# A change to a kernel

A Trainium2 kernel in Tile. Each change is traced through the code before it is run; then its result is given, and at the end why.

## The inputs

From the reference program:

~~~python
D_MODEL = 1024
BATCH = 1
SEQ = 512
DEPTH = 1
D_MIX = D_MODEL
ATT_HEADS = 8
ATT_KV_HEADS = 2
ATT_HEAD_DIM = 64
WINDOW = 128
ATT_BLOCK = 128
GLA_HEADS = 4
GLA_DK = 64
GLA_DV = 128
GLA_GATE_RANK = 16
GLA_TAU = 16.0
GLA_CHUNK = 64
PEER_HEADS = 8
PEER_QDIM = 256
N_KEYS = 128
N_EXPERTS = N_KEYS * N_KEYS
PEER_TOPK = 16
PEER_BLOCK = 128
NORM_EPS = 1e-6
ATT_Q_W = ATT_HEADS * ATT_HEAD_DIM
ATT_KV_W = ATT_KV_HEADS * ATT_HEAD_DIM
GLA_QK_W = GLA_HEADS * GLA_DK
GLA_V_W = GLA_HEADS * GLA_DV
IN_SIZES = (ATT_Q_W, ATT_KV_W, ATT_KV_W, GLA_QK_W, GLA_QK_W, GLA_V_W, GLA_V_W, GLA_GATE_RANK)
IN_WIDTH = sum(IN_SIZES)
kernel_name = "hymba_swa_sink_gla_peer_adaln"
_drawn_inputs = setup_inputs
def setup_inputs(seed: int = 0) -> dict:
    key = jax.random.key(seed)
    ks = jax.random.split(key, 20)
    f32 = jnp.float32
    nrm = lambda k, shape, s: jax.random.normal(k, shape, f32) * s
    L = DEPTH
    return {
        "x": nrm(ks[0], (BATCH, SEQ, D_MODEL), 1.0),
        "c": nrm(ks[1], (BATCH, D_MODEL), 1.0),
        "w_ada": nrm(ks[2], (L, D_MODEL, 6 * D_MODEL), 0.5 * D_MODEL ** -0.5),
        "b_ada": nrm(ks[3], (L, 6 * D_MODEL), 0.02),
        "norm1_w": 1.0 + nrm(ks[4], (L, D_MODEL), 0.02),
        "w_in": nrm(ks[5], (L, D_MODEL, IN_WIDTH), D_MODEL ** -0.5),
        "attn_sinks": nrm(ks[6], (L, ATT_HEADS), 0.5),
        "gla_gate_up": nrm(ks[7], (L, GLA_GATE_RANK, GLA_QK_W), GLA_GATE_RANK ** -0.5),
        "gla_gate_bias": nrm(ks[8], (L, GLA_QK_W), 0.1),
        "gla_norm_w": 1.0 + nrm(ks[9], (L, GLA_DV), 0.02),
        "w_out": nrm(ks[10], (L, D_MIX, D_MODEL), D_MIX ** -0.5),
        "norm2_w": 1.0 + nrm(ks[11], (L, D_MODEL), 0.02),
        "peer_wq": nrm(ks[12], (L, D_MODEL, PEER_HEADS * PEER_QDIM), D_MODEL ** -0.5),
        "peer_subkeys": nrm(ks[13], (L, PEER_HEADS, 2, N_KEYS, PEER_QDIM // 2), (PEER_QDIM // 2) ** -0.5),
        "peer_u": nrm(ks[14], (L, N_EXPERTS, D_MODEL), D_MODEL ** -0.5),
        "peer_v": nrm(ks[15], (L, N_EXPERTS, D_MODEL), (PEER_HEADS * PEER_TOPK) ** -0.5),
        "final_norm_w": 1.0 + nrm(ks[16], (D_MODEL,), 0.02),
    }
def setup_inputs(seed=0):
    import zlib
    import numpy as np
    out = dict(_drawn_inputs(seed))
    spreads = {}
    factors = {'b_ada': 3.9,
     'norm1_w': 8.0,
     'attn_sinks': 180.879,
     'gla_gate_bias': 8.0,
     'gla_norm_w': 8.0,
     'norm2_w': 8.0,
     'peer_wq': 3.964,
     'peer_subkeys': 3.954,
     'peer_u': 4.394,
     'peer_v': 3.926,
     'final_norm_w': 24.939}
    for name, (base, spread) in spreads.items():
        noise = np.random.default_rng([zlib.crc32(name.encode()), seed]).standard_normal(out[name].shape)
        drawn = base * np.exp(spread * noise) if base else spread * noise
        out[name] = __import__('jax').numpy.asarray(drawn.astype(out[name].dtype))
    for name, factor in factors.items():
        out[name] = (out[name] * factor).astype(out[name].dtype)
    return out
~~~

## The kernel

This version passes the check below. Parts that the changes do not touch are left out, as marked.

~~~python
from contextlib import ExitStack, nullcontext
import concourse.bass as bass
import concourse.tile as tile
from concourse import mybir
from concourse._compat import with_exitstack
F32 = mybir.dt.float32
FR = mybir.dt.float32r
BF = mybir.dt.bfloat16
I32 = mybir.dt.int32
U32 = mybir.dt.uint32
AF = mybir.ActivationFunctionType
OP = mybir.AluOpType
AX = mybir.AxisListType
PSUM = bass.MemoryType.PSUM
P = 128
D = 1024
KD = 8
NT = 4
T = 512
# ... lines 20 to 23 left out
NL = 7
DENSE = (0, 1, 2)
# ... lines 26 to 40 left out
def peer_block_kernel(ctx: ExitStack, tc: tile.TileContext, a: dict, out: bass.AP):
    nc = tc.nc
    cp = ctx.enter_context(tc.tile_pool(name="cp", bufs=1, side="left"))
# ... lines 44 to 48 left out
    def raw(shape, name):
        return st.tile(shape, F32, tag="raw", bufs=3, name=name)
    def hilo(src, shape, name, lo_eng):
        pool, bufs = ring["hl"]
        hi = pool.tile(shape, FR, tag="hi", bufs=bufs, name=name + "h")
        lo = pool.tile(shape, FR, tag="lo", bufs=bufs, name=name + "l")
        nc.scalar.activation(hi, src, AF.Copy)
        lo_eng.tensor_tensor(lo, src, hi, OP.subtract)
        return hi, lo
    def mm3(acc, lh, ll, rh, rl, start, stop):
        nc.tensor.matmul(acc, lh, rh, start=start, stop=False)
        nc.tensor.matmul(acc, lh, rl, start=False, stop=False)
        return nc.tensor.matmul(acc, ll, rh, start=False, stop=stop)
    def bcast_load(t, src, n):
        return nc.sync.dma_start(t, bass.AP(tensor=src.tensor, offset=src.offset, ap=[[0, P], [1, n]]))
    def rstd_of(pool, ss, n, w, name, eng=None):
# ... lines 65 to 68 left out
        eng.tensor_scalar(m, ss, 1.0 / n, EPS, op0=OP.mult, op1=OP.add)
# ... lines 70 to 73 left out
        eng.tensor_scalar(t, t, -0.5, 1.5, op0=OP.mult, op1=OP.add)
# ... lines 75 to 81 left out
    iop = cp.tile([P, P], I32, name="iop")
    nc.gpsimd.iota(iop, pattern=[[1, P]], base=0, channel_multiplier=-1)
    ident = cp.tile([P, P], F32, name="ident")
    nc.vector.tensor_scalar(ident, iop, 0.0, None, op0=OP.is_equal)
    ion = cp.tile([P, P], F32, name="ion")
    nc.gpsimd.iota(ion, pattern=[[1, P]], base=0, channel_multiplier=0, allow_small_or_imprecise_dtypes=True)
    iob = cp.tile([P, 16], BF, name="iob")
    nc.vector.tensor_copy(iob, ion[:, :16])
    ones = cp.tile([P, P], F32, name="ones")
    nc.vector.memset(ones, 1.0)
# ... lines 92 to 95 left out
    scs = cp.tile([P, KD], F32, name="scs")
    x1d = dr.tile([NT, P, D], F32, name="x1d")
# ... lines 98 to 101 left out
    def bank(name, tag="m"):
        return banks["pool"].tile([P, 512], F32, tag=tag, bufs=BUFS[tag], name=name)
# ... lines 104 to 108 left out
    frG = frG_s.enter_context(tc.tile_pool(name="frG", bufs=1, side="right"))
    frT = frT_s.enter_context(tc.tile_pool(name="frT", bufs=1, side="right"))
    frA = frA_s.enter_context(tc.tile_pool(name="frA", bufs=1, side="right"))
    ring["hl"] = (frA, 3)
    qT = frT.tile([P, 4, T], F32, name="qT")
    kT = frT.tile([P, T], F32, name="kT")
    vN = frT.tile([P, NT, P], F32, name="vN")
    gate1b = frG.tile([P, D], F32, name="gate1b")
    la, gq, gk = [], [], []
    for i in range(2):
        for nm, lst in (("la", la), ("gq", gq), ("gk", gk)):
            lst.append(frG.tile([P, 2, 2, P], F32, tag="blk", bufs=6, name=f"{nm}{i}"))
    gv = [frG.tile([P, 512], F32, tag="gv", bufs=NT, name=f"gv{n}") for n in range(NT)]
    Eg = frG.tile([P, NL + 2, 512], F32, tag="Eg", bufs=1, name="Eg")
    gg = [Eg[:, n, :] for n in range(NT)]
    mixA = [frG.tile([P, 4, P], F32, tag="mixA", bufs=NT + 1, name=f"mixA{n}") for n in range(NT)]
    xn = list(zip(gv, gg))
    for n in range(NT):
        for q in range(2):
            nc.sync.dma_start(xn[n][q], a["x"][n * P:(n + 1) * P, q * 512:(q + 1) * 512])
    glrT = frA.tile([16, T], F32, name="glrT")
    gup = frA.tile([16, 256], F32, name="gup")
    am = frT.tile([P, 256], BF, name="am")
    nc.vector.memset(am, 0.0)
    identb = frT.tile([P, P], BF, name="identb")
    nc.vector.tensor_copy(identb, ident)
    nc.gpsimd.affine_select(am[:, :P], am[:, :P], pattern=[[1, P]], compare_op=OP.is_gt, fill=NEG,
# ... lines 136 to 159 stand in the diff
    S = [frG.tile([P, 2, P], F32, name=f"S{j}") for j in range(2)]
# ... lines 161 to 167 stand in the diff
        nc.scalar.activation(scs, cT, AF.Exp, scale=-1.0)
# ... lines 169 to 185 stand in the diff
            for q in range(2):
                qs = slice(q * 512, (q + 1) * 512)
                pb = pbank(f"gb{v}{q}")
                nc.tensor.matmul(pb, ones, acc[:, qs], start=True, stop=True)
                nc.vector.tensor_tensor(dst[:, qs], ba[:, qs], pb, OP.add)
        else:
            pb = bank(f"mt{v}") if pb is None else pb
            for i in range(KD):
                nc.tensor.matmul(pb[:, i:i + 1], acc[:, i * P:(i + 1) * P], ones[:, 0:1], start=True, stop=True)
            nc.vector.tensor_tensor(modT[:, v * 8:v * 8 + 8], pb[:, 0:8], badaT[:, v * 8:v * 8 + 8], OP.add)
            if v == 4:
                nc.vector.scalar_tensor_tensor(aT[:, 1, :], modT[:, v * 8:v * 8 + 8], 1.0, n2T, op0=OP.add, op1=OP.mult)
    hTh = frA.tile([P, KD, T], FR, name="hTh")
    hTl = frA.tile([P, KD, T], FR, name="hTl")
    wg = frA.tile([P, KD, 16], F32, name="wg")
    wgh = frA.tile([P, KD, 16], FR, name="wgh")
    wgl = frA.tile([P, KD, 16], FR, name="wgl")
    mtb = bank("mt")
    wraw = {}
    def fetch(src, g, w, name):
        wraw[name, g] = raw([P, KD, w], f"{name}{g}")
        nc.sync.dma_start(wraw[name, g], src)
    homes = ([qT[:, k, :] for k in range(4)] + [t.rearrange("p a b -> p (a b)") for t in mixA],
             [t.rearrange("p n j t -> p (n j t)") for i in range(2) for t in (la[i], gq[i], gk[i])]
             + [kT, vN.rearrange("p n t -> p (n t)")])
    def quarter_load(q):
        ws = homes[q % 2]
        if q % 2 == 0:
            for k in (0, 2):
                nc.sync.dma_start(qT[:, k:k + 2, :], a["w_mod"][q, :, k:k + 2, :])
        for k in range(0 if q % 2 else 4, KD):
            nc.sync.dma_start(ws[k], a["w_mod"][q, :, k, :])
    sums = {}
    def quarter_sum(q, ks):
        if q not in sums:
            sums[q] = frA.tile([P, D], F32, tag="m4", bufs=2, name=f"macc{q}")[:, :512]
        acc, ws = sums[q], homes[q % 2]
        for k in ks:
            if k == 0:
                nc.vector.tensor_scalar(acc, ws[k], scs[:, k:k + 1], None, op0=OP.mult)
            else:
                nc.vector.scalar_tensor_tensor(acc, ws[k], scs[:, k:k + 1], acc, op0=OP.mult, op1=OP.add)
    def quarter_columns(q):
        acc = sums.pop(q)
        for v in (1, 0):
            for i in range(2):
                o, e = v * 8 + 2 * q + i, v * 256 + i * P
                nc.tensor.matmul(mtb[:, o:o + 1], acc[:, e:e + P], ones[:, 0:1], start=True, stop=True)
    def quarter_rows(q):
        two = lambda t: t[:, 0:16].rearrange("p (v e) -> p v e", v=2)[:, :, 2 * q:2 * q + 2]
        nc.vector.tensor_tensor(two(modT), two(mtb), two(badaT), OP.add)
        nc.vector.scalar_tensor_tensor(aT[:, 0, 2 * q:2 * q + 2], modT[:, 8 + 2 * q:10 + 2 * q], 1.0,
                                       n1T[:, 2 * q:2 * q + 2], op0=OP.add, op1=OP.mult)
    dg = Eg[:, 6, :].rearrange("p (n t) -> p n t", n=NT)
    xts, h32s, rs, sss = {}, {}, [], []
    def square(n, q):
        if n % 2 == 0 and q == 0:
            sss.append(frA.tile([P, 2, 2], F32, tag="ss", bufs=2, name=f"ssa{n}"))
        nc.scalar.activation(Eg[:, 4 + q, :], xn[n][q], AF.Square, accum_out=sss[-1][:, n % 2, q:q + 1])
    def roots(eng):
        s = sss[-1]
        eng.tensor_tensor(s[:, :, 0], s[:, :, 0], s[:, :, 1], OP.add)
        rs.append(rstd_of(frA, s[:, :, 0], float(D), 2, f"ra{len(rs)}", eng))
    def xt_part(q, ns):
        if q not in xts:
            xts[q] = bank2(f"xt{q}")
        for i in range(2):
            e = (2 * q + i) % 4 * P
            for n in ns:
                nc.tensor.matmul(xts[q][:, i, n * P:(n + 1) * P], xn[n][q // 2][:, e:e + P], dg[:, n, :],
                                 start=True, stop=True)
    def h_row(k):
        src = xts[k // 2][:, k % 2, :]
        h32s[k] = frA.tile([P, T], F32, tag="h32", bufs=4, name=f"h32_{k}")
        for d in (hTh[:, k, :], h32s[k]):
            nc.scalar.activation(d, src, AF.Identity, bias=modT[:, k:k + 1], scale=aT[:, 0, k:k + 1])
        if k % 2:
            xts.pop(k // 2)
    def h_low(k):
        nc.vector.tensor_tensor(hTl[:, k, :], h32s.pop(k), hTh[:, k, :], OP.subtract)
# ... lines 266 to 276 stand in the diff
        ks = slice(4 * s, 4 * s + 4)
        nc.sync.dma_start(wraw["wi", g][:, ks, :], a["w_in"][g][:, ks, :])
    def first_products(k, accs):
        ops = []
        for g, s, p in accs:
            if g is None:
                ops.append((p, wgh[:, k, :], wgl[:, k, :]))
            else:
                h, l = w34[g, k // 4]
                ops.append((p, h[:, k % 4, s * P:(s + 1) * P], l[:, k % 4, s * P:(s + 1) * P]))
        jobs = [(p, h, hTh, k == 0, False) for p, h, l in ops]
        jobs[1:1] = [(ops[0][0], ops[0][2], hTh, False, False)]
        jobs += [(p, h, hTl, False, i == 0 and k == KD - 1) for i, (p, h, l) in enumerate(ops)]
        jobs += [(p, l, hTh, False, k == KD - 1) for p, h, l in ops[1:]]
        return [(lambda p=p, w=w, r=r, s=s, e=e: nc.tensor.matmul(p, w, r[:, k, :], start=s, stop=e))
                for p, w, r, s, e in jobs]
    def run(jobs):
        for j in jobs:
            j()
    with tc.manual_schedule(engines={mybir.EngineType.PE, mybir.EngineType.Activation, mybir.EngineType.DVE,
                                     mybir.EngineType.SP, mybir.EngineType.Pool}):
        quarter_load(0)
# ... lines 299 to 305 stand in the diff
            square(n, q)
        roots(nc.vector)
        for n in range(2):
            nc.vector.tensor_scalar(dg[:, n, :], ident, rs[0][:, n:n + 1], None, op0=OP.mult)
        for n, q in ((2, 0), (2, 1), (3, 0), (3, 1)):
            square(n, q)
        xt_part(0, (0, 1))
        roots(nc.gpsimd)
        for n in range(2, NT):
            nc.scalar.activation(dg[:, n, :], ident, AF.Copy, scale=rs[1][:, n - 2:n - 1])
# ... lines 316 to 328 stand in the diff
        A, B3, B4 = (None, 0, pg), [(3, s, p3[s]) for s in range(2)], [(4, s, p4[s]) for s in range(2)]
        quarter_columns(0)
        for q in range(4):
            k0, k1 = 2 * q, 2 * q + 1
# ... lines 333 to 391 stand in the diff
            fetch(src, g, w, name)
        r = wraw.pop((name, g))
        parts = []
        for s in range(2):
            parts.append(hilo(r[:, 4 * s:4 * s + 4, :], [P, 4, w], f"{name}{g}_{s}", engs[s]))
        return lambda k: (parts[k // 4][0][:, k % 4, :], parts[k // 4][1][:, k % 4, :])
    def evict(pt, dest, scale):
        if isinstance(dest, list):
            for i, d in enumerate(dest):
                nc.scalar.activation(d, pt[:, i * 256:(i + 1) * 256].rearrange("p (n t) -> p n t", n=2), AF.Copy,
                                     scale=scale)
        else:
            nc.scalar.activation(dest, pt, AF.Copy, scale=scale)
    def proj_T(g, dests, new_bank=pbank, scale=1.0):
        w = load_group(a["w_in"][g], g, 256, "wi", (nc.vector, nc.vector))
        for s in range(2):
# ... lines 408 to 413 left out
    def proj_N(g, dst, col):
        w = load_group(a["w_in"][g], g, 256, "wi", (nc.vector, nc.vector))
        for n in range(0, NT, 2):
            pt = pbank(f"pn{g}{n}").rearrange("p (a b) -> p a b", a=2)
            for s in range(2):
# ... lines 419 to 422 left out
                nc.scalar.activation(dst[n + s][:, col:col + 256], pt[:, s, :], AF.Copy)
    def decays():
        nc.scalar.activation(glrT, pg, AF.Copy)
        for j in range(2):
            pz = bank(f"pz{j}")
            nc.tensor.matmul(pz, gup[:, j * P:(j + 1) * P], glrT, start=True, stop=True)
            z = frA.tile([P, T], F32, tag="h32", bufs=4, name=f"z{j}")
            e = frA.tile([P, T], F32, tag="h32", bufs=4, name=f"e{j}")
# ... lines 431 to 434 left out
            for i in range(2):
                tsl = slice(i * 256, (i + 1) * 256)
                two = lambda t: t[:, tsl].rearrange("p (n t) -> p n t", n=2)
                nc.vector.scalar_tensor_tensor(la[i][:, :, j, :], two(z), 0.0, two(e), op0=OP.min, op1=OP.subtract)
    def attention(n):
        W = P if n == 0 else 256
        nh = W // P
        k0 = max(n - 1, 0) * P
        mask = am[:, 256 - W:]
        po = bank(f"po{n}", "po")
        for jj in range(2):
            sS = frT.tile([P, 4, W], F32, tag="sS", bufs=2, name=f"sS{n}{jj}")
            hs = slice(4 * jj, 4 * jj + 4)
            pa = [bank(f"sc{n}{jj}{s}").rearrange("p (j w) -> p j w", j=2) for s in range(2)]
            for s in range(2):
                nc.tensor.matmul(pa[s][:, :, :W], identb, mask[:, None, :].to_broadcast([P, 2, W]),
                                 start=True, stop=False)
            for j in range(2):
                for s in range(2):
                    r = slice(s * 64, s * 64 + 64)
                    nc.tensor.matmul(pa[s][:, j, :W], qT[r, 2 * jj + j, n * P:(n + 1) * P], kT[r, k0:k0 + W],
                                     start=False, stop=(j == 1))
            mx = frT.tile([P, 4], F32, tag="mx", bufs=2, name=f"mx{n}{jj}")
            nmx = frT.tile([P, 4], F32, tag="nmx", bufs=2, name=f"nmx{n}{jj}")
            Z = frT.tile([P, 4], F32, tag="Z", bufs=2, name=f"Z{n}{jj}")
            es = frT.tile([P, 4], F32, tag="es", bufs=2, name=f"es{n}{jj}")
            for s in range(2):
                nc.vector.tensor_reduce(mx[:, 2 * s:2 * s + 2], pa[s][:, :, :W], axis=AX.X, op=OP.max)
            nc.vector.tensor_tensor(mx, mx, sink[:, hs], OP.max)
            nc.vector.tensor_scalar(nmx, mx, -1.0, None, op0=OP.mult)
            for h in range(4):
                nc.scalar.activation(sS[:, h, :], pa[h // 2][:, h % 2, :W], AF.Exp, bias=nmx[:, h:h + 1], accum_out=Z[:, h:h + 1])
            nc.vector.tensor_tensor(es, sink[:, hs], mx, OP.subtract)
            nc.scalar.activation(es, es, AF.Exp)
            nc.vector.tensor_tensor(Z, Z, es, OP.add)
            nc.vector.reciprocal(Z, Z)
            for h in range(4):
                nc.vector.tensor_scalar(sS[:, h, :], sS[:, h, :], Z[:, h:h + 1], None, op0=OP.mult)
            per = 4 // nh
            for hp in range(0, 4, per):
                heads = (0, 2, 1, 3)[hp:hp + per]
                PT = frT.tile([P, per, nh, P], F32, tag="PT", bufs=2, name=f"PT{n}{jj}{hp}")
                pt = bank(f"pt{n}{jj}{hp}", "pt").rearrange("p (a b c) -> p a b c", a=per, b=nh)
                for i, h in enumerate(heads):
                    for b in range(nh):
                        nc.tensor.transpose(pt[:, i, b, :], sS[:, h, b * P:(b + 1) * P], ident)
                nc.scalar.activation(PT, pt, AF.Copy)
                for i0 in range(0, per, 2):
                    for b in range(nh):
                        for i in (i0, i0 + 1):
                            s, j = divmod(heads[i], 2)
# ... lines 486 to 488 left out
        nc.scalar.activation(mixA[n].rearrange("p a b -> p (a b)"), po, AF.Copy)
    def gla_prep(i):
        flat = lambda t: t.rearrange("p n j t -> p (n j t)")
        q, k = flat(gq[i]), flat(gk[i])
        b = frG.tile([P, 512], F32, tag="b", bufs=1, name=f"b{i}")
        for n in range(2):
            c2 = slice(n * 256, (n + 1) * 256)
            nc.vector.tensor_tensor_scan(b[:, c2], sm, flat(la[i])[:, c2], 0.0, op0=OP.mult, op1=OP.add)
        E = Eg
        grp = lambda t, w: t.rearrange("p (g w) -> p g w", w=w)
        for L in range(NL):
            m = 64 >> L
            bv = grp(b, 2 * m)
            nc.vector.tensor_tensor(grp(E[:, L, :], 2 * m), bv, bv[:, :, m - 1:m].to_broadcast([P, 256 // m, 2 * m]),
                                    OP.subtract)
        bv = grp(b, P)
        nc.vector.tensor_tensor(grp(E[:, NL, :], P), bv, bv[:, :, P - 1:P].to_broadcast([P, 4, P]), OP.subtract)
        nc.scalar.activation(E[:, :NL, :], E[:, :NL, :], AF.Abs)
        nc.scalar.activation(E[:, :NL + 1, :], E[:, :NL + 1, :], AF.Exp, scale=-1.0 / TAU)
        nc.scalar.activation(E[:, NL + 1, :], b, AF.Exp, scale=1.0 / TAU)
        for L in range(NL):
            m = 64 >> L
            ev = grp(E[:, L, :], 2 * m)
            nc.vector.tensor_tensor(ev[:, :, m:], ev[:, :, m:], grp(q, 2 * m)[:, :, m:], OP.mult)
            nc.vector.tensor_tensor(ev[:, :, :m], ev[:, :, :m], grp(k, 2 * m)[:, :, :m], OP.mult)
        kl = frG.tile([P, 512], F32, tag="kl", bufs=2, name=f"kl{i}")
        qe = frG.tile([P, 512], F32, tag="qe", bufs=2, name=f"qe{i}")
        el = frG.tile([P, 4], F32, tag="el", bufs=2, name=f"el{i}")
# ... lines 517 to 566 stand in the diff
            gsl = slice(h * P, (h + 1) * P)
            if n > 0:
                nc.tensor.matmul(go[:, gsl], qe[:, off + j * P:off + (j + 1) * P], S[j][:, s, :], start=True, stop=False)
            nc.tensor.matmul(go[:, gsl], at[:, 2 * s + j], gv[n][:, gsl], start=(n == 0), stop=True)
        if n < NT - 1:
            pk = bank(f"pk{n}", "pt")
            for j in range(2):
                nc.tensor.transpose(pk[:, j * P:(j + 1) * P], kl[:, off + j * P:off + (j + 1) * P], ident)
            kn = frG.tile([P, 256], F32, tag="kn", bufs=1, name=f"kn{n}")
            nc.scalar.activation(kn, pk[:, :256], AF.Copy)
            pS = bank(f"pS{n}", "pt")
            for h in range(4):
                j, s = divmod(h, 2)
                nc.tensor.matmul(pS[s * 64:s * 64 + 64, j * P:(j + 1) * P], kn[:, h * 64:(h + 1) * 64],
                                 gv[n][:, h * P:(h + 1) * P], start=True, stop=True)
            for h in range(4):
                j, s = divmod(h, 2)
                r = slice(s * 64, s * 64 + 64)
                nc.vector.scalar_tensor_tensor(S[j][r, s, :], S[j][r, s, :], el[r, n % 2 * 2 + j:n % 2 * 2 + j + 1],
                                               pS[r, j * P:(j + 1) * P], op0=OP.mult, op1=OP.add)
        sq = frG.tile([P, P], F32, tag="gsq", bufs=1, name=f"gsq{n}")
        ss = frG.tile([P, 4], F32, tag="gss", bufs=2, name=f"gss{n}")
        for h in range(4):
            nc.scalar.activation(sq, go[:, h * P:(h + 1) * P], AF.Square, accum_out=ss[:, h:h + 1])
        r4 = rstd_of(frG, ss, float(P), 4, f"gr{n}")
        for h in range(4):
            gsl = slice(h * P, (h + 1) * P)
# ... lines 594 to 600 left out
    def gla_gate(n):
# ... lines 602 to 605 left out
            nc.tensor.transpose(pt[:, h * P:(h + 1) * P], gv[n][:, h * P:(h + 1) * P], ident)
        gh = frG.tile([P, 512], FR, tag="gv", bufs=NT, name=f"gh{n}")
        gl = frG.tile([P, 512], FR, tag=("kl", "qe")[n % 2], bufs=2, name=f"gl{n}")
        nc.scalar.activation(gh, pt, AF.Copy)
        nc.vector.tensor_tensor(gl, pt, gh, OP.subtract)
        al = frG.tile([P, 4, P], FR, tag="mixA", bufs=NT + 1, name=f"al{n}")
        ah = frG.tile([P, 4, P], FR, tag="blk", bufs=6, name=f"ah{n}")
        nc.scalar.activation(ah, mixA[n], AF.Copy)
        nc.vector.tensor_tensor(al, mixA[n], ah, OP.subtract)
        mixd[n] = ([ah[:, k, :] for k in range(4)] + [gh[:, k * P:(k + 1) * P] for k in range(4)],
                   [al[:, k, :] for k in range(4)] + [gl[:, k * P:(k + 1) * P] for k in range(4)])
    mixd, ungated = {}, []
    for s in range(2):
        evict(p3[s], [t[:, :, s, :] for t in gq], 0.125)
    del p3
    decays()
# ... lines 622 to 627 stand in the diff
    vT = frA.tile([P, T], F32, tag="h32", bufs=4, name="vT")
    proj_T(2, (kT, vT))
    pv = bank("pv")
    for n in range(NT):
        nc.tensor.transpose(pv[:, n * P:(n + 1) * P], vT[:, n * P:(n + 1) * P], ident)
    nc.scalar.activation(vN.rearrange("p a b -> p (a b)"), pv, AF.Copy)
    gla_scores(0)
    attention(0)
# ... lines 636 to 654 stand in the diff
    for t in gg:
        g3 = t.rearrange("p (a b) -> p a b", b=P)
        nc.vector.tensor_tensor(g3, g3, gnw[:, None, :].to_broadcast([P, 4, P]), OP.mult)
    gla_state(2, True)
    gla_state(3, True)
    frA_s.close()
    frT_s.close()
    frW_s = ExitStack()
    frW = frW_s.enter_context(tc.tile_pool(name="frW", bufs=1, side="right", reuse_waits="tile"))
    h2p = ctx.enter_context(tc.tile_pool(name="h2p", bufs=1, side="left", reuse_waits="tile"))
    h2Th = h2p.tile([P, KD, T], FR, name="h2Th")
    h2Tl = h2p.tile([P, KD, T], FR, name="h2Tl")
    h2n = h2p.tile([P, D], F32, name="h2n")
    ix_u = h2p.tile([P, P], I32, name="ix_u")
    ix_v = h2p.tile([P, P], I32, name="ix_v")
    gg_g = h2p.tile([P, P], F32, name="gg_g")
    hl = ctx.enter_context(tc.tile_pool(name="hl", bufs=1, side="left", reuse_waits="tile"))
    ring["hl"] = (hl, 4)
    def mixers(n0):
        pair = (n0, n0 + 1)
        x1s = []
        for n in pair:
            x1s.append(frW.tile([P, D], F32, tag="x1", bufs=4, name=f"x1_{n}"))
            nc.sync.dma_start(x1s[-1], a["x"][n * P:(n + 1) * P, :])
        for q in range(2):
            qs = slice(q * 512, (q + 1) * 512)
            pw = [bank(f"pw{n}{q}") for n in pair]
            for k4 in range(0, KD, 4):
                wo = raw([P, 4, 512], f"wo{n0}{q}{k4}")
                nc.sync.dma_start(wo, a["w_out"][:, k4:k4 + 4, qs])
                for j in range(0, 4, 2):
                    oh, ol = hilo(wo[:, j:j + 2, :], [P, 2, 512], f"wo{n0}{q}{k4}{j}", nc.vector)
                    for k in (k4 + j, k4 + j + 1):
                        for i, n in enumerate(pair):
                            mm3(pw[i], mixd[n][0][k], mixd[n][1][k], oh[:, k % 2, :], ol[:, k % 2, :], k == 0,
                                k == KD - 1)
            for i, n in enumerate(pair):
                mg = frW.tile([P, 512], F32, tag="mg", bufs=2, name=f"mg{n}{q}")
                nc.vector.tensor_tensor(mg, pw[i], gate1b[:, qs], OP.mult)
                nc.vector.tensor_tensor(x1s[i][:, qs], x1s[i][:, qs], mg, OP.add)
        for i, n in enumerate(pair):
            second_norm(n, x1s[i])
    def second_norm(n, x1):
        xn2 = frW.tile([P, D], F32, tag="xn2", bufs=2, name=f"xn2_{n}")
# ... lines 699 to 701 left out
        r = rstd_of(frW, ss, float(D), 1, f"rb{n}")
        nc.vector.tensor_scalar(xn2, x1, r, None, op0=OP.mult)
        if n == 0:
            h32 = frW.tile([P, KD, P], F32, name="h2_0")
        else:
            if n == 1:
                second_norm.h32 = frG.tile([P, NL + 2, 512], F32, tag="Eg", bufs=1, name="h2_123")
            h32 = second_norm.h32[:, 2 * n - 2:2 * n, :].rearrange("p a (b c) -> p (a b) c", c=P)
        for half in range(2):
            if half == 0 and n % 2 == 0:
                second_norm.two = bank2(f"x2t{n}")
            pt = second_norm.two[:, half] if n % 2 == 0 else bank(f"x2t{n}{half}", ("pt", "po")[half])
# ... lines 714 to 717 left out
            for i in range(4):
                k = 4 * half + i
                if i % 2:
                    nc.vector.tensor_scalar(h32[:, k, :], pt[:, i, :], aT[:, 1, k:k + 1], modT[:, 24 + k:25 + k],
                                            op0=OP.mult, op1=OP.add)
                else:
                    nc.scalar.activation(h32[:, k, :], pt[:, i, :], AF.Identity, bias=modT[:, 24 + k:25 + k],
                                         scale=aT[:, 1, k:k + 1])
        nc.scalar.activation(h2Th[:, :, n * P:(n + 1) * P], h32, AF.Copy)
        nc.vector.tensor_tensor(h2Tl[:, :, n * P:(n + 1) * P], h32, h2Th[:, :, n * P:(n + 1) * P], OP.subtract)
        if n == GB:
            two = bank2("h2n")
            for half in range(2):
                pb = two[:, half]
                for i in range(4):
                    nc.tensor.transpose(pb[:, i * P:(i + 1) * P], h32[:, 4 * half + i, :], ident)
                nc.scalar.activation(h2n[:, half * 512:(half + 1) * 512], pb, AF.Copy)
    gsp = dr.tile([P // 4, 2, P, 2, TU], F32, name="gsp")
    ges, last_gelu = {}, {}
    def u_load(c):
        u_part.raw[c % 2] = raw([P, 2, KD, P], f"u{c}")
        nc.sync.dma_start(u_part.raw[c % 2], a["uT"][c // 4 + (c % 2) * (P // 4)])
# ... lines 740 to 752 left out
    def u_part(c, lo_eng=None, after=None):
# ... lines 754 to 756 left out
        with tc.issue_after(gelus[-4].ins) if len(gelus) > 3 and lo_eng is None else nullcontext():
            uh, ul = hilo(u_part.raw[c % 2][:, j], [P, KD, P], f"uc{c}", lo_eng or nc.vector)
        with tc.issue_after(after.ins) if after is not None else nullcontext():
# ... lines 760 to 764 left out
    u_part.raw = {}
# ... lines 766 to 770 left out
    def candidates(n, h0, nh):
# ... lines 772 to 774 left out
        nc.gpsimd.tensor_tensor(cas[:, :, 0:16], v2, v1[:, :, 0:1].to_broadcast([P, nh, 16]), OP.add)
        nc.gpsimd.tensor_tensor(cas[:, :, 16:72].rearrange("p h (r c) -> p h r c", c=8),
                                v1[:, :, 1:8, None].to_broadcast([P, nh, 7, 8]),
                                v2[:, :, None, 0:8].to_broadcast([P, nh, 7, 8]), OP.add)
        nc.gpsimd.tensor_tensor(cas[:, :, 72:80], v1[:, :, 8:16], v2[:, :, 0:1].to_broadcast([P, nh, 8]), OP.add)
        bv, bp = BV[n], BP[n]
        for i in range(nh):
            h = h0 + i
            ca = cas[:, i, :]
            cb = CB[h % 2]
            nc.vector.max(bv[:, h, 0:8], ca)
            nc.vector.max_index(bp[:, h, 0:8], bv[:, h, 0:8], ca)
            nc.vector.match_replace(cb, bv[:, h, 0:8], ca, FMIN)
            nc.vector.max(bv[:, h, 8:16], cb)
            nc.vector.max_index(bp[:, h, 8:16], bv[:, h, 8:16], cb)
    def wq_head(h):
# ... lines 791 to 794 left out
        pq = [pbank(f"pq{h}{s}") if h == 0 else bank(f"pq{h}{s}", "m" if h % 2 == 0 else ("pt", "po")[s]) for s in range(2)]
        width = T // 2 if h < 2 else T
        for t0 in range(0, T, width):
            ts = slice(t0, t0 + width)
            for s in range(2):
# ... lines 800 to 803 left out
                nc.scalar.activation(qh[:, s, ts], pq[s][:, ts], AF.Copy)
        two = bank2(f"pss{h}")
        for n0 in range(0, NT, 2):
            pt = two[:, n0 // 2].rearrange("p (a b c) -> p a b c", a=2, b=2)
# ... lines 808 to 812 left out
            nc.scalar.activation(sc, pt, AF.Copy)
# ... lines 814 to 829 left out
    heads = {}
    def route_heads():
        g = rt.tile([P, NT, 16, 8], F32, name="g")
        kb = rt.tile([P, 2, NT, 16, 8], BF, name="kb")
        zz = rt.tile([P, NT, 8], F32, name="zz")
        tmp = rt.tile([P, 4, NT, 16, 8], F32, tag="gs", bufs=2, name="rtmp")
        pf, rf, k2 = tmp[:, 0], tmp[:, 1], tmp[:, 2]
        pr, k1 = tmp[:, 3].bitcast(U32), tmp[:, 3]
        bv = BVa[:, 0].rearrange("p n h k -> p n k h")
        bp = BVa[:, 1].bitcast(U32).rearrange("p n h k -> p n k h")
        nc.vector.tensor_tensor(g, bv, bv[:, :, 0:1].to_broadcast([P, NT, 16, 8]), OP.subtract)
# ... lines 841 to 846 left out
        nc.vector.tensor_scalar(k1, rf, -1.0, 0.0, op0=OP.add, op1=OP.max)
# ... lines 848 to 860 left out
        heads["ti"] = tib = rt.tile([P, NT, 2, 16, 8], BF, name="tib")
# ... lines 862 to 867 left out
        I = rt.tile([P, 2, P], F32, tag="I", bufs=3, name=f"I{n}")
# ... lines 869 to 900 left out
    CG = 8
# ... lines 902 to 905 left out
    def gate_transposes(n):
# ... lines 907 to 915 left out
        pair = lambda v: v.rearrange("p (g r) -> p g r", r=2)
# ... lines 917 to 920 left out
    def gate_parts(n):
        gp3, pt, r = trs[n][1:]
        pair = lambda v: v.rearrange("p (g r) -> p g r", r=2)
# ... lines 924 to 927 left out
    def gate_rest(n):
        gp3, pt, r = trs[n][1:]
        pair = lambda v: v.rearrange("p (g r) -> p g r", r=2)
# ... lines 931 to 1089 left out
    def weigh():
        while waiting:
            sl = waiting.pop(0)
# ... lines 1093 to 1124 left out
    rt = rt_s.enter_context(tc.tile_pool(name="rt", bufs=1, side="right", reuse_waits="tile"))
# ... lines 1126 to 1140 left out
    CB = [msc[:, 768 + i * 80:768 + (i + 1) * 80] for i in range(2)]
# ... lines 1142 to 1235 left out
    pacc = ctx.enter_context(tc.tile_pool(name="pacc", bufs=1, space=PSUM, side="right", reuse_waits="tile"))
    acc = [pacc.tile([P, 512], F32, name=f"acc{i}") for i in range(2 * len(DENSE))]
# ... lines 1238 to 1303 left out
    def loads(i):
        at = lambda x, n: step[x] <= i + n
# ... lines 1306 to 1326 left out
    hl, bufs = ring["hl"]
# ... lines 1328 to 1331 left out
    def prep(i, extra=()):
# ... lines 1333 to 1338 left out
        else:
            src = vraw.pop(c)
            h, l = halves([P, D], f"vc{c}")
            A = gates_r[c // CG][:, :, c % CG, :]
# ... lines 1343 to 1399 left out
        nc.scalar.activation(half(w, q), half(w, q), AF.Copy, scale=fin[n][4])
# ... lines 1401 to 1412 left out
    def gate2_sums():
        assert all(f is gather_v for f, s in gathers[gather_to.n:])
        for q in range(2):
            pb = pbank(f"g2b{q}")
# ... lines 1417 to 1470 left out
    w2 = spare("w2")
# ... lines 1472 to 1492 left out
    nc.vector.tensor_scalar(half(w2, 1), half(w2, 1), fin[n2][4], None, op0=OP.mult)
    store(n2, 1, w2)
def layouts(inp):
# ... lines 1496 to 1501 left out
    wa = g["w_ada"][0]
# ... lines 1503 to 1512 left out
    heads = np.arange(512).reshape(8, 64)
# ... lines 1514 to 1547 left out
~~~

## The check

Each version is built for the chip and then run in the instruction-level simulator with its race detector on. The run must end, and the outputs must be finite and agree with the reference within bounds. A version can fail by a data race, a semaphore race, a deadlock, NaN or inf, wrong values, a read of memory that it has not written, or a refusal by the build. The simulator fills memory that was never written with NaN and refuses most reads of bytes that still belong to an earlier tile. Tile gives a tile its slot at its first write; tiles of one tag take their slots in the order in which the code first writes them, while other ready work may be reordered; a deadlock over slots is found when the kernel is built.

## Change 1, to the kernel above

~~~diff
--- before.py
+++ after.py
@@ -136,24 +136,28 @@
                             base=0, channel_multiplier=-1)
     nc.gpsimd.affine_select(am[:, P:], am[:, P:], pattern=[[-1, P]], compare_op=OP.is_ge, fill=NEG,
                             base=0, channel_multiplier=1)
-    LW = range(2, NL)
-    lm = frG.tile([P, NL + 1, 32], BF, name="lm")
-    ia = frA.tile([P, 32], I32, tag="h32", bufs=4, name="ia")
-    ib = frA.tile([P, 32], I32, tag="h32", bufs=4, name="ib")
-    nc.gpsimd.iota(ia, pattern=[[1, 32]], base=0, channel_multiplier=0)
-    for b in range(4):
-        nc.gpsimd.iota(ib[b * 32:(b + 1) * 32], pattern=[[0, 32]], base=0, channel_multiplier=1)
-    xf = frA.tile([P, 2, 32], F32, name="xf")
+    LW = range(1, NL)
+    lm = frG.tile([P, NL, 64], BF, name="lm")
+    ia = frA.tile([P, 64], I32, tag="h32", bufs=4, name="ia")
+    ib = frA.tile([P, 64], I32, tag="h32", bufs=4, name="ib")
+    nc.gpsimd.iota(ia, pattern=[[1, 64]], base=0, channel_multiplier=0)
+    for b in range(2):
+        nc.gpsimd.iota(ib[b * 64:(b + 1) * 64], pattern=[[0, 64]], base=0, channel_multiplier=1)
+    xf = frA.tile([P, 2, 64], F32, name="xf")
     nc.vector.tensor_tensor(xf[:, 1], ia, ib, OP.subtract)
     nc.vector.tensor_tensor(ia, ia, ib, OP.bitwise_xor)
     nc.vector.tensor_copy(xf[:, 0], ia)
-    nc.vector.tensor_scalar(lm[:, NL, :], xf[:, 1], 0.0, None, op0=OP.is_gt)
-    nc.vector.tensor_tensor(xf[:, 0], xf[:, 0], lm[:, NL, :], OP.mult)
+    nc.vector.tensor_scalar(lm[:, NL - 1, :], xf[:, 1], 0.0, None, op0=OP.is_gt)
+    nc.vector.tensor_tensor(xf[:, 0], xf[:, 0], lm[:, NL - 1, :], OP.mult)
     for L in LW:
         m = 64 >> L
-        nc.vector.tensor_scalar(lm[:, L, :], xf[:, 0], float(m), None, op0=OP.is_ge)
-        nc.vector.scalar_tensor_tensor(lm[:, L, :], xf[:, 0], float(2 * m), lm[:, L, :], op0=OP.is_lt, op1=OP.mult)
-    nc.vector.tensor_scalar(lm[:, NL, :], xf[:, 1], 0.0, None, op0=OP.is_equal)
+        nc.vector.tensor_scalar(lm[:, L - 1, :], xf[:, 0], float(m), None, op0=OP.is_ge)
+        nc.vector.scalar_tensor_tensor(lm[:, L - 1, :], xf[:, 0], float(2 * m), lm[:, L - 1, :], op0=OP.is_lt, op1=OP.mult)
+    nc.vector.tensor_scalar(lm[:, NL - 1, :], xf[:, 1], 0.0, None, op0=OP.is_equal)
+    sel = frA.tile([P, 2], F32, name="sel")
+    nc.gpsimd.memset(sel, 0.0)
+    for s in range(2):
+        nc.gpsimd.memset(sel[s * 64:s * 64 + 64, s:s + 1], 1.0)
     sm = frG.tile([P, 256], F32, name="sm")
     nc.vector.memset(sm, 1.0)
     nc.vector.memset(sm.rearrange("p (a b) -> p a b", a=2)[:, :, 0:1], 0.0)
@@ -161,7 +165,7 @@
     for t in S:
         nc.gpsimd.memset(t, 0.0)
     atz = [frG.tile([P, 4, P], F32, name=f"at{i}") for i in range(NT)]
-    atc = [frG.tile([P, 4, 32], F32, name=f"atc{i}") for i in range(2)]
+    atc = [frG.tile([P, 4, 64], F32, name=f"atc{i}") for i in range(2)]
     for t in atz + atc:
         nc.gpsimd.memset(t, 0.0)
     def silu_c():
@@ -169,17 +173,22 @@
         nc.vector.tensor_scalar(scs, scs, 1.0, None, op0=OP.add)
         nc.vector.reciprocal(scs, scs)
         nc.vector.tensor_tensor(scs, scs, cT, OP.mult)
-    def mod_part(v, pool, tag, bufs, pb=None, dst=None):
+    def mod_part(v, pool, tag, bufs, pb=None, dst=None, ws=None):
         acc = pool.tile([P, D], F32, tag=tag, bufs=bufs, name=f"macc{v}")
-        for k2 in range(0, KD, 2):
-            w = raw([P, 2, D], f"wa{v}_{k2}")
-            nc.sync.dma_start(w, a["w_ada"][k2 * P:(k2 + 2) * P, (v - 2) * D:(v - 1) * D].rearrange("(k p) d -> p k d", p=P))
-            for i in range(2):
-                k = k2 + i
-                if k == 0:
-                    nc.vector.tensor_scalar(acc, w[:, i, :], scs[:, 0:1], None, op0=OP.mult)
-                else:
-                    nc.vector.scalar_tensor_tensor(acc, w[:, i, :], scs[:, k:k + 1], acc, op0=OP.mult, op1=OP.add)
+        cs = slice((v - 2) * D, (v - 1) * D)
+        for k in range(KD):
+            if ws is not None:
+                w = ws[k]
+                nc.sync.dma_start(w, a["w_ada"][k * P:(k + 1) * P, cs])
+            else:
+                if k % 2 == 0:
+                    w2 = raw([P, 2, D], f"wa{v}_{k}")
+                    nc.sync.dma_start(w2, a["w_ada"][k * P:(k + 2) * P, cs].rearrange("(k p) d -> p k d", p=P))
+                w = w2[:, k % 2, :]
+            if k == 0:
+                nc.vector.tensor_scalar(acc, w, scs[:, 0:1], None, op0=OP.mult)
+            else:
+                nc.vector.scalar_tensor_tensor(acc, w, scs[:, k:k + 1], acc, op0=OP.mult, op1=OP.add)
         if dst is not None:
             ba = pool.tile([P, D], F32, tag=tag, bufs=bufs, name=f"ba{v}")
             bcast_load(ba, a["b_ada"][0:1, v * D:(v + 1) * D], D)
@@ -266,11 +275,11 @@
     w34 = {}
     def w_alloc(g, s):
         w34[g, s] = [frA.tile([P, 4, 256], FR, tag=t, bufs=3, name=f"wi{g}_{s}{t}") for t in ("hi", "lo")]
-    def w_split(g, s):
+    def w_high(g, s):
+        nc.scalar.activation(w34[g, s][0], wraw["wi", g][:, 4 * s:4 * s + 4, :], AF.Copy)
+    def w_low(g, s):
         h, l = w34[g, s]
-        w = wraw["wi", g][:, 4 * s:4 * s + 4, :]
-        nc.scalar.activation(h, w, AF.Copy)
-        nc.gpsimd.tensor_tensor(l, w, h, OP.subtract)
+        nc.vector.tensor_tensor(l, wraw["wi", g][:, 4 * s:4 * s + 4, :], h, OP.subtract)
     def w_load(g, s):
         if s == 0:
             wraw["wi", g] = raw([P, KD, 256], f"wi{g}")
@@ -299,7 +308,6 @@
         nc.sync.dma_start(wg, a["w_glr"])
         w_load(3, 0)
         quarter_load(1)
-        w_load(3, 1)
         w_load(4, 0)
         silu_c()
         for n, q in ((0, 0), (0, 1), (1, 0), (1, 1)):
@@ -316,13 +324,13 @@
         quarter_sum(0, range(KD))
         xt_part(0, (2, 3))
         quarter_load(2)
+        w_load(3, 1)
         w_load(4, 1)
         nc.scalar.activation(wgh, wg, AF.Copy)
-        nc.gpsimd.tensor_tensor(wgl, wg, wgh, OP.subtract)
         w_alloc(3, 0)
-        w_split(3, 0)
         w_alloc(4, 0)
         w_alloc(3, 1)
+        w_high(3, 0)
         pg = pbank("pglr")[:16, :]
         p3 = [pbank("pj30"), bank("pj31")]
         p4 = [bank("pj40", "pt"), bank("pj41", "po")]
@@ -333,59 +341,58 @@
             nxt = q + 1
             if nxt < 4:
                 quarter_sum(nxt, (0,))
+            if q == 0:
+                nc.vector.tensor_tensor(wgl, wg, wgh, OP.subtract)
+                w_low(3, 0)
             quarter_rows(q)
-            if q == 1:
-                h_row(k0)
-                w_split(4, 0)
-                h_row(k1)
-            else:
-                h_row(k0)
-                h_row(k1)
+            h_row(k0)
+            h_row(k1)
             if q == 0:
-                w_split(3, 1)
-            j0, j1 = (first_products(k, [A] + B3 + (B4 if q > 1 else [])) for k in (k0, k1))
+                w_high(4, 0)
+            elif q == 1:
+                w_high(3, 1)
             if nxt < 4:
                 quarter_sum(nxt, (1, 2))
             h_low(k0)
             if nxt < 4:
                 quarter_sum(nxt, (3, 4))
             h_low(k1)
+            if q < 2:
+                w_low(*((4, 0), (3, 1))[q])
             if nxt < 4:
                 quarter_sum(nxt, (5, 6, 7))
-            run(j0)
             if q == 0:
+                run(first_products(k0, [A] + B3))
                 xt_part(1, range(NT))
-                run(j1[:3])
+                run(first_products(k1, [A] + B3))
+                run(first_products(k0, B4))
                 quarter_columns(1)
-                run(j1[3:])
+                run(first_products(k1, B4))
                 quarter_load(3)
                 bcast_load(sink, a["sinks"], 8)
                 bcast_load(gnw, a["gnw"], P)
                 nc.sync.dma_start(gup, a["gup"])
                 fetch(a["w_in"][0], 0, 256, "wi")
-            elif q == 1:
-                run(j1)
+                continue
+            run(first_products(k0, [A] + B3 + B4))
+            if nxt < 4:
+                xt_part(nxt, range(NT))
+            jobs = first_products(k1, [A] + B3 + B4)
+            run(jobs[:6])
+            if nxt < 4:
+                quarter_columns(nxt)
+            run(jobs[6:])
+            jobs = None
+            if q == 1:
                 w34.pop((3, 0))
+                w34.pop((4, 0))
                 w_alloc(4, 1)
-                w_split(4, 1)
-                xt_part(2, range(NT))
-                for k in range(4):
-                    ops = B4
-                    run(first_products(k, ops))
-                    if k == 0:
-                        quarter_columns(2)
-                w34.pop((4, 0))
-            elif q == 2:
-                xt_part(3, range(NT))
-                run(j1[:6])
-                quarter_columns(3)
-                run(j1[6:])
-            else:
-                run(j1)
+                w_high(4, 1)
+                w_low(4, 1)
     w34.clear()
     wraw.pop(("wi", 3))
     wraw.pop(("wi", 4))
-    j0 = j1 = A = B3 = B4 = ops = None
+    jobs = A = B3 = B4 = None
     del mtb
     def load_group(src, g, w, name, engs):
         if (name, g) not in wraw:
@@ -517,50 +524,49 @@
         nc.vector.tensor_tensor(kl, E[:, NL, :], k, OP.mult)
         nc.vector.tensor_tensor(qe, E[:, NL + 1, :], q, OP.mult)
         nc.vector.tensor_copy(el, grp(E[:, NL + 1, :], P)[:, :, P - 1])
-        preps[i] = q, k, E, kl, qe, el
+        qk = E[:, NL + 1, :]
+        nc.gpsimd.tensor_tensor(qk, q, k, OP.mult)
+        pb = bank(f"pd{i}")
+        for n in range(2):
+            for j in range(2):
+                nc.tensor.matmul(pb[:, 4 * n:4 * n + 4].rearrange("p (s j) -> p s j", j=2)[:, :, j],
+                                 qk[:, n * 256 + j * P:n * 256 + (j + 1) * P], sel, start=True, stop=True)
+        pd = frG.tile([P, 2, 4], F32, tag="pd", bufs=2, name=f"pd{i}")
+        nc.vector.tensor_copy(pd.rearrange("p n h -> p (n h)"), pb[:, 0:8])
+        preps[i] = E, pd, kl, qe, el
     preps = {}
     def gla_scores(n):
-        q, k, E = preps[n // 2][:3]
+        E, pd = preps[n // 2][:2]
         off = n % 2 * 256
         U16 = mybir.dt.uint16
         late = lambda v, m: v.rearrange("p (g w) -> p g w", w=2 * m)[:, :, m:]
-        at, tc32 = atz[n], atc[n % 2]
+        at, tc64 = atz[n], atc[n % 2]
         pa = bank2(f"pa{n}").rearrange("p s (j w) -> p (s j) w", j=2)
         heads = [(j, s, slice(s * 64, s * 64 + 64), off + j * P) for j in range(2) for s in range(2)]
         for j, s, r, c in heads:
             nc.tensor.matmul(pa[:64, 2 * s + j, :64], E[r, 0, c:c + 64], E[r, 0, c + 64:c + P], start=True, stop=True)
-        for B in (0, 64):
-            for j, s, r, c in heads:
-                nc.tensor.matmul(pa[B:B + 32, 2 * s + j, 64:96], E[r, 1, c + B:c + B + 32],
-                                 E[r, 1, c + B + 32:c + B + 64], start=True, stop=True)
         nc.scalar.activation(at[:64, :, 64:], pa[:64, :, :64], AF.Copy)
-        for B in (0, 64):
-            nc.scalar.activation(at[B:B + 32, :, B + 32:B + 64], pa[B:B + 32, :, 64:96], AF.Copy)
-        for L in (*LW, NL):
-            m = 64 >> L
-            for b0 in (0, 64):
+        for L in LW:
+            lo = 64 + (L - 1) * 32
+            for B in (0, 64):
                 for j, s, r, c in heads:
-                    for b in (b0, b0 + 32):
-                        cb = slice(c + b, c + b + 32)
-                        if L < NL:
-                            lo = 96 + (L - 2) * 16
-                            nc.tensor.matmul(pa[b:b + 32, 2 * s + j, lo:lo + 16], E[r, L, cb], late(E[r, L, cb], m),
-                                             start=True, stop=True)
-                        else:
-                            nc.tensor.matmul(pa[b:b + 32, 2 * s + j, 176:208], k[r, cb], q[r, cb], start=True, stop=True)
+                    cb = slice(c + B, c + B + 64)
+                    nc.tensor.matmul(pa[B:B + 64, 2 * s + j, lo:lo + 32], E[r, L, cb], late(E[r, L, cb], 64 >> L),
+                                     start=True, stop=True)
         for L in LW:
             m = 64 >> L
-            lo = 96 + (L - 2) * 16
-            nc.vector.copy_predicated(tc32.rearrange("p h (g w) -> p h g w", w=2 * m)[:, :, :, m:],
-                                      late(lm[:, L, :], m).bitcast(U16)[:, None].to_broadcast([P, 4, 16 // m, m]),
-                                      pa[:, :, lo:lo + 16].rearrange("p h (g w) -> p h g w", w=m))
-        nc.vector.copy_predicated(tc32, lm[:, NL, :].bitcast(U16)[:, None].to_broadcast([P, 4, 32]), pa[:, :, 176:208])
-        for b in range(0, P, 32):
-            nc.scalar.activation(at[b:b + 32, :, b:b + 32], tc32[b:b + 32], AF.Copy)
+            lo = 64 + (L - 1) * 32
+            nc.vector.copy_predicated(tc64.rearrange("p h (g w) -> p h g w", w=2 * m)[:, :, :, m:],
+                                      late(lm[:, L - 1, :], m).bitcast(U16)[:, None].to_broadcast([P, 4, 32 // m, m]),
+                                      pa[:, :, lo:lo + 32].rearrange("p h (g w) -> p h g w", w=m))
+        nc.vector.copy_predicated(tc64, lm[:, NL - 1, :].bitcast(U16)[:, None].to_broadcast([P, 4, 64]),
+                                  pd[:, n % 2, :][:, :, None].to_broadcast([P, 4, 64]))
+        for b in (0, 64):
+            nc.scalar.activation(at[b:b + 64, :, b:b + 64], tc64[b:b + 64], AF.Copy)
     def gla_state(n, gated):
         at = atz[n]
         off = n % 2 * 256
-        kl, qe, el = preps[n // 2][3:]
+        kl, qe, el = preps[n // 2][2:]
         go = bank(f"go{n}", "po")
         for h in range(4):
             j, s = divmod(h, 2)
@@ -622,6 +628,11 @@
     for s in range(2):
         evict(p4[s], [t[:, :, s, :] for t in gk], 1.0)
     del p4
+    pair = lambda t: t.rearrange("p a b -> p (a b)")
+    two = [frT.tile([P, 4, 256], F32, tag="sS", bufs=2, name=f"wm{i}") for i in range(2)]
+    mod_part(2, frA, "m4", 2, dst=gate1b, ws=[pair(t) for t in two] + [pair(Eg[:, 4:6, :]), pair(Eg[:, 7:9, :])] +
+             [pair(t[:, i:i + 2, :]) for t in (qT, Eg) for i in (0, 2)])
+    two = None
     proj_T(0, (qT[:, 0, :], qT[:, 1, :]), scale=0.125)
     gla_prep(0)
     proj_T(1, (qT[:, 2, :], qT[:, 3, :]), bank, scale=0.125)
@@ -636,19 +647,18 @@
     gla_scores(1)
     gla_prep(1)
     proj_N(5, gv, 0)
-    mod_part(2, frA, "m4", 2, dst=gate1b)
     attention(1)
     proj_N(6, gv, 256)
-    mod_part(3, frA, "m4", 2)
     gla_scores(2)
     gla_state(0, False)
     attention(2)
     gla_scores(3)
     gla_state(1, False)
     proj_N(7, gg, 0)
-    mod_part(4, frA, "m4", 2)
     attention(3)
     proj_N(8, gg, 256)
+    mod_part(3, frA, "m4", 2)
+    mod_part(4, frA, "m4", 2)
     for t in gg:
         nc.scalar.activation(t, t, AF.Silu)
     tc.keep_in_program_order(nc.scalar.preload_act_table_set("natural_log_exp_and_others"))
~~~

### Trace

1. The hunks in order.
- Masks: `lm` becomes [P,7,64] bf16, `ia`, `ib`, `xf` 64 wide, `LW = range(1, NL)`; new `sel` [P,2] in frA.
- `atc` becomes [P,4,64].
- `mod_part` gains `ws`, one borrowed SBUF view per k.
- `w_split` becomes `w_high` (ScalarE) and `w_low` (VectorE); tags `hi`, `lo`, bufs 3.
- `w_load(3, 1)` moves after `quarter_load(2)`; `wgl` moves to VectorE.
- The manual-schedule loop is reordered; banks `pg`, `p3`, `p4`, `mtb`, `xts`.
- `gla_prep` adds `qk` in `Eg[:, 8]`, bank `pd{i}` (tag m), tile `pd`.
- `gla_scores` uses 64-blocks, `pa` columns 64..256.
- `mod_part(2)` moves before `proj_T(0)`, using tag `sS`, `qT`, `Eg`; `mod_part(3)`, `(4)` move after `proj_N(8)`.

2. Masks. Is every row of `lm` written? L=1..6 writes rows 0..5, and row 6 gets `is_gt`, then `is_equal`. `ib[b*64:(b+1)*64]` for b=0,1 fills all 128 partitions with p mod 64, and `ia` is the column. For L=1, m=32 keeps xor in [32,64) with column > row; L=6, m=1 keeps xor = 1. Each pair above the diagonal in a 64-block has exactly one top bit, so the masks partition those pairs.

3. `sel`. It is memset to 0, then column s is 1 on partitions 64s..64s+63. Its last read is in `gla_prep(1)`, which precedes `frA_s.close()`.

4. Space. `lm` goes 512 to 896 B (+384), `atc` 2×512 to 2×1024 (+1024), `pd` 2×32 (+64), `xf` +256, `sel` +32, about 1.7 KiB per partition. The `wm` tiles are 4 KiB, the size `sS` already has at W=256. The total cannot be formed from the printed lines.

5. Slots of `hi` and `lo`. First writes of `hi`: (3,0), (4,0) at q=0, (3,1) at q=1, then (4,1). The fourth needs (3,0) or (4,0) released; their last readers are the k=3 products at q=1, all issued before `w_alloc(4, 1)`. Can those products wait on anything behind `w_high(4, 1)` in the ScalarE queue? They need `h_row(3)`, `h_low(3)` and `quarter_columns(2)`, which needs `quarter_sum(2, (5, 6, 7))`; all are earlier in program order. `lo` follows the same order: (3,0), (4,0), (3,1), (4,1). At q=2 `w34[g, 1]` exists for both groups. No cycle forms.

6. Accumulation groups in the loop. At q=0, B4 runs alone for k=0, 1. With `ops` = two p4 entries and k=0 the jobs are p40 h·hTh start, p40 l·hTh, p41 h·hTh start, p40 h·hTl, p41 h·hTl, p41 l·hTh: three terms each, start first. k=2..7 run as [A]+B3+B4, with stops at k=7. `quarter_columns` writes `mtb`, a separate bank. `wgl` and `w_low(3, 0)` are written at the head of q=0, before the first product.

7. `xts` lifetime. `xt_part(nxt)` follows `h_row(k1)`, which pops `xts[q]`, so one pair is live at a time. `w_load(3, 1)` writes `wraw["wi", 3][:, 4:8]` before `w_high(3, 1)` at q=1; `raw` first writes stay wi3, wi4, wi0 within bufs 3.

8. Borrowed homes of `mod_part(2)`. `ws` has 8 views of 1024 floats: wm0, wm1, Eg 4:6, Eg 7:9, qT 0:2, qT 2:4, Eg 0:2, Eg 2:4. Is live data overwritten? `gg[n] = Eg[:, n]` held x columns 512..1023, last read in `xt_part(3)`. Rows 4, 5 were scratch of `square`. `qT` held `w_mod` quarter 2, read by `quarter_sum(2)`. `proj_T(0)`, `proj_T(1)` and `gla_prep(0)` rewrite `qT` and `Eg` later, within the same tiles, so Tile orders them after the sums. Slots of `sS` go to wm0, wm1 first and free after k=0, 1. In tag `m4`, both `macc2`, `macc3` of the quarters are released before `acc` and `ba`. `cs` for v=2 is columns 0..1023, as in the old slice.

9. `qk` in `Eg[:, 8]`. The reads into `qe` and `el` come first in program order; the GpSimd write follows as a tracked write-after-read. All operands are SBUF, legal for GpSimd. `gla_prep(1)` rewrites row 8 after the `pd0` matmuls.

10. The `pd` matmuls. Output columns are 4n+2s+j: j=0 writes {0,2}, j=1 writes {1,3}, n=1 adds 4. Contraction over partitions with `sel` gives Σ q·k of head s per token, on the token's partition. Each matmul has `start=True`. Do later starts damage earlier columns? The Trainium skill, "PSUM — Partial Sum Buffer", states that a first matmul clears written-bits, not data, and nothing here accumulates. Columns 0..7 are all written before the copy. `pd[:, n % 2, :]` index 2s+j equals the head index of `pa` and `at`.

11. `gla_scores` columns. lo = 64, 96, …, 224 for L=1..6, ending at 256, the width w. Rows B..B+63 for B=0, 64 cover all partitions. For L=1 the stationary block is 64 columns, with k-weighted early halves and q-weighted late halves; `late(...)` gives 32 columns. Rows from late halves are products of q with q, masked out by step 2 and finite, since every factor exp(−|·|/τ) is at most 1. Shapes: out [P,4,32/m,m], mask and source the same. The lower triangle of `tc64` stays at its memset 0; `at[64:, :, :64]` stays 0.

12. Row tiles in `pa`. s=0 uses rows 0..63 into bank 0, s=1 rows 64..127 into bank 1, since the head index is 2s+j with two heads per bank. The same page forbids different row tiles in one bank at the same time; that does not occur. The ScalarE copy from `pa[:64, :, :64]` lies between matmuls into the same banks, a pair Tile serializes per bank. Each `copy_predicated` has at most one PSUM input, and its SBUF inputs start at partition 0.

13. Moved `mod_part(3)`, `(4)`. They write `modT[:, 24:40]` and `aT[:, 1]`, read first in `second_norm`, after `frA_s.close()`. Their `raw` tiles follow wi8 and free in order. The extra tag-m bank `pd{i}` is released by the copy right after; `BUFS` is left out. `mtb` is deleted and `decays` banks are finished, so no long-lived m bank blocks it.

14. Weighing. No race, cycle, unwritten read or wrong index was found. The riskiest new access is the DMA of `w_ada` into `qT` and `Eg`, closed by the earlier last reads in `quarter_sum(2)` and `xt_part(3)` and by the later rewrites in `proj_T(0)`, `proj_T(1)` and `gla_prep(0)`. The open risk is a build refusal for the added 1.7 KiB. The version is expected to pass.

Verdict before the run: it passes the check (chance of passing: 74 in 100).

### Result

The version passed the check.

## Why change 1 passed

A near version failed with a data race:

~~~text
PsumBankConflict: PSUM bank conflict (core 0): PE WRITE(pd0_693) and the earlier PE WRITE(pd0_693) both use PSUM bank 2, partitions 0-31, and nothing orders them: the earlier instruction is PE instruction #225 and engine PE is only synchronized with PE instructions through #220. PSUM collision: two Tensor Engine matmuls from different row tiles (stationary operands at SBUF partitions 0 and 64, tiling mode 64x128) write the same PSUM bank quadrant (partitions 0-127 and 0-127) without ordering. The PE array runs different row tiles of one tiling mode concurrently; on trn2 this is NRT error 1004 (PSUM_COLLISION) at 4 or more fp32 columns per matmul and silently wrong sums at 1-2 columns.
[cut]
~~~

From that version to this one:

~~~diff
--- before.py
+++ after.py
@@ -155,4 +155,8 @@
         nc.vector.scalar_tensor_tensor(lm[:, L - 1, :], xf[:, 0], float(2 * m), lm[:, L - 1, :], op0=OP.is_lt, op1=OP.mult)
     nc.vector.tensor_scalar(lm[:, NL - 1, :], xf[:, 1], 0.0, None, op0=OP.is_equal)
+    sel = frA.tile([P, 2], F32, name="sel")
+    nc.gpsimd.memset(sel, 0.0)
+    for s in range(2):
+        nc.gpsimd.memset(sel[s * 64:s * 64 + 64, s:s + 1], 1.0)
     sm = frG.tile([P, 256], F32, name="sm")
     nc.vector.memset(sm, 1.0)
@@ -526,8 +530,6 @@
         for n in range(2):
             for j in range(2):
-                for s in range(2):
-                    o = 4 * n + 2 * s + j
-                    nc.tensor.matmul(pb[:, o:o + 1], qk[s * 64:s * 64 + 64, n * 256 + j * P:n * 256 + (j + 1) * P],
-                                     ones[s * 64:s * 64 + 64, 0:1], start=True, stop=True)
+                nc.tensor.matmul(pb[:, 4 * n:4 * n + 4].rearrange("p (s j) -> p s j", j=2)[:, :, j],
+                                 qk[:, n * 256 + j * P:n * 256 + (j + 1) * P], sel, start=True, stop=True)
         pd = frG.tile([P, 2, 4], F32, tag="pd", bufs=2, name=f"pd{i}")
         nc.vector.tensor_copy(pd.rearrange("p n h -> p (n h)"), pb[:, 0:8])
~~~

The place most open to failure is the new group of `pd` matmuls in `gla_prep`, which all write one PSUM bank, `pb = bank(f"pd{i}")`. The deciding rule is on the Trainium skill page "PSUM — Partial Sum Buffer", and the message repeats it: matmuls from different row tiles of one tiling mode must not write the same PSUM bank quadrant unordered, because the array runs them concurrently.

The near version looped over `s` with `qk[s * 64:s * 64 + 64, ...]` and `ones[s * 64:s * 64 + 64, 0:1]`. Its stationary operands started at partitions 0 and 64, and both wrote partitions 0-127 of `pd0`, which matches the message for #225 in bank 2. Its outputs were one column wide, the width at which the message gives silently wrong sums on trn2.

This version contracts over all 128 partitions, `qk[:, n * 256 + j * P:...]`, against `sel`, whose column s is 1 only on partitions 64s..64s+63. All four matmuls use the full array height, so there is no second row tile; `sel` separates the heads, into columns 4n+2s+j.

`gla_scores` still uses row tiles 0 and 64, but `pa[..., 2 * s + j, ...]` puts each s in its own bank. The pass comes from the simulator; a chip run is not run.

The trace in hindsight. Step 10 decided it by noting that the `pd` matmuls contract over all partitions with `sel`, but it closed only the written-bits question. It did not ask about row tiles in bank `pd{i}`, the fault the near run shows; step 12 applied that rule to `pa` alone. Step 14 ranked the `w_ada` loads into `qT` and `Eg` as riskiest instead.

Step 13 is false in one detail that does not affect the result: `modT[:, 32:40]` is read first inside `mod_part(4)` itself, by the `scalar_tensor_tensor` that forms `aT[:, 1, :]`; the printed lines of `second_norm` read only `modT[:, 24:32]` and `aT[:, 1]`.

Steps 7 and 12 rested on `bank2`, and step 13 on `BUFS`, both left out; step 4 could not form the SBUF total. The pass settles that the added bytes, about 1.7 KiB per partition, fit and that the slots of `hi`, `lo`, `sS` and tag m form no cycle.

To carry over. When a change adds matmuls that write one PSUM tile, check the start partition of each stationary operand: slices at partitions 0 and 64 are different row tiles, and where they are of one tiling mode and write the same PSUM bank quadrant they need a wait or an explicit drain between them, or a change such as separate banks or a single 128-partition contraction against a selector such as `sel`.
